# A change to a kernel

A Trainium2 kernel in raw Bass. Each change is traced through the code before it is run; then its result is given, and at the end why.

## The inputs

From the reference program:

~~~python
D_MODEL = 1024
BATCH = 1
SEQ = 1024
DEPTH = 1
DEC_BATCH = 8
DEC_SEQ = 8
PAST_LEN = 1024
PAGE_SIZE = 128
SB_HEADS = 8
SB_HEAD_DIM = 64
SB_WIDTH = SB_HEADS * SB_HEAD_DIM
Q_BLOCK = 128
SB_BIAS_INIT = -6.0
SSM_INNER = D_MODEL
SSM_HEAD_DIM = 64
SSM_HEADS = SSM_INNER // SSM_HEAD_DIM
SSM_GROUPS = 2
SSM_STATE = 128
CONV_WIDTH = 4
SSM_CHUNK = 128
CONV_DIM = SSM_INNER + 2 * SSM_GROUPS * SSM_STATE
PEER_HEADS = 8
PEER_KEYS = 128
PEER_EXPERTS = PEER_KEYS * PEER_KEYS
PEER_KEY_DIM = 256
PEER_TOPK = 16
PEER_TOKEN_BLOCK = 128
EPS = 1e-6
IN_SPLIT_SIZES = (SB_WIDTH, SB_WIDTH, SB_WIDTH, SSM_INNER, CONV_DIM, SSM_HEADS, D_MODEL, D_MODEL)
IN_PROJ_COLS = 3 * SB_WIDTH + SSM_INNER + CONV_DIM + SSM_HEADS + 2 * D_MODEL
kernel_name = 'hybrid_stickbreak_ssd_peer_decode_step'
~~~

The reference program's inputs, by name, type and shape:

~~~text
x_prompt: float32 [1, 1024, 1024]
x_sample: float32 [8, 8, 1024]
cache_k: float32 [1, 80, 128, 8, 64]
cache_v: float32 [1, 80, 128, 8, 64]
state_conv: float32 [1, 8, 3, 1536]
state_ssm: float32 [1, 8, 16, 64, 128]
page_table: int32 [8, 8]
c_prompt: float32 [1, 1024]
c_sample: float32 [8, 1024]
norm1_w: float32 [1, 1024]
norm2_w: float32 [1, 1024]
w_ada: float32 [1, 1024, 6144]
b_ada: float32 [1, 6144]
w_in: float32 [1, 1024, 6160]
sb_bias: float32 [1, 8]
conv_w: float32 [1, 4, 1536]
conv_b: float32 [1, 1536]
dt_bias: float32 [1, 16]
a_log: float32 [1, 16]
d_skip: float32 [1, 16]
ssm_norm_w: float32 [1, 1024]
w_br_attn: float32 [1, 512, 1024]
w_br_ssm: float32 [1, 1024, 1024]
w_out: float32 [1, 1024, 1024]
peer_w_query: float32 [1, 1024, 2048]
peer_keys1: float32 [1, 128, 128]
peer_keys2: float32 [1, 128, 128]
peer_u: float32 [1, 16384, 1024]
peer_v: float32 [1, 16384, 1024]
norm_f_w: float32 [1024]
~~~

## The kernel

This version passes the check below. Parts that the changes do not touch are left out, as marked.

~~~python
from contextlib import ExitStack, contextmanager
import numpy as np
import concourse.bass as bass
from concourse import mybir
ALU = mybir.AluOpType
ACT = mybir.ActivationFunctionType
AX = mybir.AxisListType
F32 = mybir.dt.float32
F16 = mybir.dt.float16
I32 = mybir.dt.int32
U32 = mybir.dt.uint32
P = 128
D = 1024
KC = D // P
SEQ = 1024
NSEQ = 8
LS = 8
TS = NSEQ * LS
T = SEQ + TS
SPLITS = ((0, 384), (384, 384), (768, 320))
NS = len(SPLITS)
HEADS, HD = 8, 64
AW = HEADS * HD
SH, SP_ = 16, 64
# ... lines 25 to 32 left out
TILES = SEQ // P
TP = (TILES + 1) * P
EH, TOPK, NK = 8, 16, 128
GRP = 4
NGRP = NK // GRP
TB = 32
TD = (TILES - 1) * P - TS
NTB = TD // TB
DSPLITS = ((0, TD // 2), (TD // 2, TD // 2))
ND = len(DSPLITS)
FULL = EH * TOPK
BLOCKS = 2
NROWS = BLOCKS * FULL
TILE_AT = tuple(range(TD, T, P)) + tuple(range(0, TD, P))
SUB = 16
# ... lines 48 to 54 left out
CH_Q, CH_K, CH_Z, CH_X, CH_G = 0, 4, 8, 16, 28
NCH = 44
RING = 4
MOD_FIRST = 2 * KC
NMOD = 6 * KC
C_ONE, C_NEG, C_NTRI, C_TRI, C_STRICT, C_ID, C_IOTA, C_BTRI, C_BSTRICT, C_SEQ, C_PAIR, C_SIDE = (
    0, 128, 256, 384, 512, 640, 768, 896, 960, 1024, 1032, 1096)
NCONST = 1098
W_N1, W_N2, W_NF, W_SSM, W_DSKIP, W_BADA, W_SB, W_CB, W_CW, W_DTB, W_AL = (
    0, 8, 16, 24, 32, 40, 88, 96, 108, 156, 172)
NPAR = 188
class Chain:
    def __init__(self, eng, sem, passed=None):
        self.eng, self.sem, self.passed, self.base, self.n = eng, sem, passed, 0, 0
    def mark(self, ins):
        self.n += 1
        ins.then_inc(self.sem, 1)
        return self.base + self.n
    def wait(self, count):
        self.eng.wait_ge(self.sem, count)
    def link(self, ins):
        self.wait(self.mark(ins))
    def link_apart(self, ins):
        self.link(ins)
        self.eng.sem_inc(self.passed, 1)
    @contextmanager
    def turns(self, i, count, per):
        start = self.base + self.n
        self.base, self.n = i * per + start, 0
        yield
        assert self.n == per, (self.n, per)
        self.base, self.n = start + count * per, 0
# ... lines 87 to 106 left out
def build(nc, a):
    with ExitStack() as top:
        taken = []
        def sem(name):
            taken.append(nc.alloc_semaphore(name=name))
            return taken[-1]
        def keep(name, shape, dt=F32):
            return top.enter_context(nc.sbuf_tensor(name, shape, dt))
        s = dict(
# ... lines 116 to 122 stand in the diff
            gain=keep("gain", [P, KC, 1 + NSEQ]),
            u_tops=keep("u_tops", [P, NK + 2 * EH]),
            v_tops=keep("v_tops", [P, NK]),
            units=keep("units", [P, 8]),
# ... lines 127 to 137 stand in the diff
                attend_phase(nc, a, s, sem)
            with nc.sbuf_tensor("y", [P, KC, T], F32) as s["y"]:
                ssd_phase(nc, a, s, sem)
                with nc.sbuf_tensor("x_again", [P, KC, T], F32) as s["x"]:
# ... lines 142 to 150 left out
        with nc.sbuf_tensor("h_parts", [P, 2, KC, T], F16) as s["h16"], \
                nc.sbuf_tensor("u_chunks", [P, 4, KC, P], F32) as s["u"], \
                nc.sbuf_tensor("u_parts", [P, 2, 4, KC, P], F16) as s["u16"]:
# ... lines 154 to 159 left out
class Norm:
    def __init__(self, nc, sem, name, src, squares, s, psum, chunks=KC, rstd=None):
        self.nc, self.src, self.sq, self.s, self.psum, self.chunks = nc, src, squares, s, psum, chunks
        self.rstd = s["rstd"] if rstd is None else rstd
        self.squared = sem(name + "_squared")
        self.added = sem(name + "_added")
        self.summed = sem(name + "_summed")
        self.meaned = sem(name + "_meaned")
        self.rooted = sem(name + "_rooted")
        self.scaled = sem(name + "_scaled")
    def square(self, act, k):
        act.activation(self.sq[:, k, :], self.src[:, k, :], ACT.Square).then_inc(self.squared, 1)
    def squares(self, act, loaded=None):
# ... lines 173 to 180 left out
        for i, (t0, n) in enumerate(SPLITS):
# ... lines 182 to 184 left out
    def add(self, dve, k):
# ... lines 186 to 188 left out
        total = self.sq[:, 0, :]
        dve.tensor_tensor(total, total, self.sq[:, k, :], ALU.add).then_inc(self.added, 1)
    def tensor(self, pe):
        ones = self.s["const"][:, C_ONE:C_ONE + P]
        pe.wait_ge(self.added, self.chunks - 1)
        for i, (t0, n) in enumerate(SPLITS):
            pe.matmul(self.psum[:, i, 0:n], ones, self.sq[:, 0, t0:t0 + n], start=True,
                      stop=True).then_inc(self.summed, 1)
# ... lines 197 to 200 left out
    def means(self, dve):
        for i, (t0, n) in enumerate(SPLITS):
            dve.wait_ge(self.summed, i + 1)
            dve.tensor_scalar(self.rstd[:, t0:t0 + n], self.psum[:, i, 0:n], 1.0 / (self.chunks * P), EPS,
                              ALU.mult, ALU.add).then_inc(self.meaned, 1)
        for i, (t0, n) in enumerate(SPLITS):
            dve.wait_ge(self.rooted, i + 1)
# ... lines 208 to 226 stand in the diff
        act.wait_ge(scaled, k + 1)
        act.activation(dst[:, k, 0:SEQ], dst[:, k, 0:SEQ], ACT.Identity, scale=s["gain"][:, k, 0:1],
                       bias=s["mod"][:, shift + k, 0:1])
class Sweep:
    def __init__(self, nc, ctx, sem, name, tops, ring, spare=()):
        self.tops, self.ring = tops, ring
        fresh = ring - len(spare)
        own = ctx.enter_context(nc.sbuf_tensor(name + "_sweep", [P, fresh, KC * P], F32)) if fresh else None
        self.buf = list(spare) + [own[:, r, :] for r in range(fresh)]
        self.loaded = [sem(f"{name}_sweep_in{r}") for r in range(ring)]
        self.swept, self.passed = sem(name + "_swept"), sem(name + "_sweep_passed")
    def load(self, pool, n, src):
        if n >= self.ring:
            pool.wait_ge(self.swept, n - self.ring + 1)
        pool.dma_start(self.buf[n % self.ring], src).then_inc(self.loaded[n % self.ring], 16)
    def load_turn(self, eng, turn, per, k, src):
        if not isinstance(turn, int) or turn * per + k >= self.ring:
            eng.wait_ge(self.swept, turn * per + (k - self.ring + 1))
        eng.dma_start(self.buf[k % self.ring], src).then_inc(self.loaded[k % self.ring], 16)
    def wait_loaded(self, eng, turn, per, k):
        eng.wait_ge(self.loaded[k % self.ring], turn * (16 * per // self.ring) + 16 * (k // self.ring + 1))
    def vector(self, dve, turn, per, k, first=0):
        self.wait_loaded(dve, turn, per, k)
        dve.sem_inc(self.passed, 1)
        n = turn * per + (first + k)
        out = self.tops[:, n:n + 1] if isinstance(n, int) else self.tops[:, bass.ds(n, 1)]
        dve.tensor_reduce(out, self.buf[k % self.ring], AX.X, ALU.max, apply_absolute_value=True).then_inc(self.swept, 1)
class Turned:
    FILLS = 2
    def __init__(self, nc, ctx, sem, name, a, s, sweep, banks):
        self.a, self.s, self.sweep, self.banks = a, s, sweep, banks
        self.rows = ctx.enter_context(nc.sbuf_tensor(name + "_rows", [P, 2, D], F32))
        self.turned, self.taken = sem(name + "_turned"), sem(name + "_turn_taken")
        self.stored = [sem(f"{name}_rows_out{r}") for r in range(2)]
    def load(self, pool, n, src):
        if n >= self.sweep.ring:
            pool.wait_ge(self.turned, (n - self.sweep.ring + 1) * self.FILLS)
        self.sweep.load(pool, n, src)
    def tensor(self, pe, turn, per, k, fill):
        at = k * self.FILLS + fill
        if fill == 0:
            self.sweep.wait_loaded(pe, turn, per, k)
        pe.wait_ge(self.taken, turn * (per * self.FILLS) + at + 1)
        bank = self.banks[at % len(self.banks)]
        src = self.sweep.buf[k % self.sweep.ring]
        for j in range(4):
            col = (fill * 4 + j) * P
            mm = pe.transpose(bank[:, j * P:(j + 1) * P], src[:, col:col + P], self.s["const"][:, C_ID:C_ID + P])
        mm.then_inc(self.turned, 1)
# ... lines 276 to 288 left out
    def begin(self, act):
        act.sem_inc(self.taken, len(self.banks))
        for r in range(2):
            act.sem_inc(self.stored[r], 16)
# ... lines 293 to 295 left out
class Scales:
    ROWS, N = 32, 3
    def __init__(self, nc, sb, sem, s, psum):
        self.s, self.ps = s, psum
        self.tops = sb("tops", [P, self.ROWS])
# ... lines 301 to 304 left out
        self.value = sb("scales", [P, 2 * self.N])
# ... lines 306 to 327 left out
    POWERS_LINKS = 5
# ... lines 329 to 333 left out
        mm = pe.matmul(bank, left(x), right(y), start=first and x == 0 and y == 0, stop=last and x == 1)
# ... lines 335 to 337 left out
        for q, (t0, n) in enumerate(SPLITS):
# ... lines 339 to 346 left out
def ada_phase(nc, a, s, sem):
    N = 1 + NSEQ
    GROUP = 4
    GROUPS = MOD_FIRST // GROUP
    with ExitStack() as ctx:
        ring = ctx.enter_context(nc.sbuf_tensor("ada_ring", [P, MOD_FIRST, KC, P], F32))
        cond = ctx.enter_context(nc.sbuf_tensor("cond", [P, KC, N], F32))
        rows = ctx.enter_context(nc.sbuf_tensor("mod_rows", [N, MOD_FIRST, P], F32))
        cond_act = s["cond_act"]
        mod_ps = ctx.enter_context(nc.psum_tensor("mod_ps", [N, GROUPS, 512], F32))
        turn_ps = ctx.enter_context(nc.psum_tensor("mod_turned", [P, MOD_FIRST, N], F32))
        sum_ps = ctx.enter_context(nc.psum_tensor("sum_ps", [P, NS, 512], F32))
        small_in = sem("small_in")
        x_in = [sem(f"x_in{k}") for k in range(2)]
        ada_in = [sem(f"ada_in{g}") for g in range(GROUPS)]
        cond_ready = sem("cond_ready")
# ... lines 363 to 369 stand in the diff
                def load_ada(groups):
                    for g in groups:
                        for c in range(g * GROUP, (g + 1) * GROUP):
                            sp.dma_start(ring[:, c, :, :], a["w_ada"][c]).then_inc(ada_in[g], 16)
# ... lines 374 to 376 left out
                load_ada(range(GROUPS // 2))
# ... lines 378 to 383 stand in the diff
                act.activation(cond_act[:, :, :], cond[:, :, :], ACT.Silu).then_inc(cond_ready, 1)
                norm.scalar(act, x_in)
                shifted(act, s, s["h"], 0, h_scaled)
            @block.tensor
            def _(pe):
# ... lines 389 to 402 left out
                for c in range(MOD_FIRST):
                    mm = pe.transpose(turn_ps[:, c, :], rows[:, c, :], s["const"][0:N, C_ID:C_ID + N])
                mm.then_inc(mod_turned, 1)
            @block.vector
            def _(dve):
                def copy_rows(g):
# ... lines 409 to 415 stand in the diff
                for g in range(GROUPS // 2, GROUPS):
# ... lines 417 to 430 stand in the diff
        next_unit = sb("next_unit", [P, 1])
        unit = sb("unit_in", [P, 1])
        wv = sb("wv", [P, KC, AW])
        wdt = sb("wdt", [P, KC, SH])
        stage = sb("stage", [P, 2, T])
        raw_p = sb("raw_p", [P, CW - 1 + SEQ])
# ... lines 437 to 439 left out
        tail = sb("tail", [P, 12, 1 + NSEQ, CW - 1])
# ... lines 441 to 447 stand in the diff
        staged = sem("proj_staged")
        stored = [sem(f"proj_stored{u}") for u in range(2)]
        raw_ready = sem("raw_ready")
        zeroed = sem("raw_zeroed")
        convolved = sem("convolved")
# ... lines 453 to 459 stand in the diff
        S_H, S_W = 0, 1
        h_hi, w_hi, h_split, w_split = sem("h_hi_in"), sem("w_hi_in"), sem("h_split_in"), sem("w_split_in")
        unit_ready = sem("unit_ready")
# ... lines 463 to 469 stand in the diff
            def _(pool):
                for n in range(SWEPT):
                    to_rows.load(pool, n, a["u"][n].rearrange("p k e -> p (k e)"))
                pool.wait_ge(sweep.swept, SWEPT)
                pool.wait_ge(to_rows.turned, SWEPT * Turned.FILLS)
                for n in range(V_TAIL):
                    at = V_STEPS + n
# ... lines 477 to 484 stand in the diff
                with sp.Fori(1, TURNS) as i:
# ... lines 486 to 491 stand in the diff
                sp.dma_start(a["v_out"][SEQ:T, :], s["v_tok"][0:TS, TILES, :]).then_inc(rows_out, 16)
                sp.wait_ge(convolved, 12)
                sp.dma_start(a["conv_out"], tail[:, :, :, :]).then_inc(rows_out, 16)
                sp.wait_ge(rows_out, 48)
                for u in range(2):
                    sp.wait_ge(stored[u], 16 * (NCH // 2 + 1))
# ... lines 498 to 621 left out
            def _(dve):
# ... lines 623 to 626 left out
                def largest(n, src):
                    link.mark(dve.tensor_reduce(scales.tops[:, n:n + 1], src, AX.X, ALU.max,
                                                apply_absolute_value=True))
# ... lines 630 to 698 left out
                def set_unit(i):
                    dve.wait_ge(banks_free, i * (RING * NS) + 2 * NS)
                    if isinstance(i, int) and i == 0:
                        link.link(dve.tensor_scalar(unit[:, :], next_unit[:, :], HD ** -0.5, None, ALU.mult))
                    else:
# ... lines 704 to 710 stand in the diff
                for k in range(KC):
                    dve.wait_ge(h_hi, k + 1)
                    rest(h16[:, 1, k, :], h[:, k, :], S_H, h16[:, 0, k, :], h_split)
                    if k < RING:
                        split(0, k)
                PER = 1 + 1 + Scales.POWERS_LINKS + 2
# ... lines 717 to 730 left out
                for t in range(TILES + 1):
# ... lines 732 to 735 left out
                    for k in range(4):
                        v_sweep.vector(dve, 0, PASS, t * 4 + k, V_STEPS)
STEPS = [(sp, kb, max(0, kb - 4 * sp) * P) for sp in range(2) for kb in range(4 * sp + 3, -1, -1)]
NSTEP = len(STEPS)
HALF = SEQ // 2
def attend_phase(nc, a, s, sem):
# ... lines 742 to 749 stand in the diff
        wgt = sb("wgt", [P, 2, HALF])
        out = sb("o_stage", [P, 2, HALF])
        bias_v = sb("bias_v", [P, 2])
        bias_a = sb("bias_a", [P, 2])
        NC_ = AW // P
# ... lines 755 to 759 left out
        ROWS = 2 * LS
# ... lines 761 to 786 left out
        chain = sem("sample_chain")
# ... lines 788 to 793 left out
        qk_in = [sem(f"qk_in{u}") for u in range(2)]
# ... lines 795 to 816 left out
        v_sweep = Sweep(nc, ctx, sem, "attend_v", s["v_tops"], 4)
# ... lines 818 to 826 left out
        with nc.Block() as block:
            @block.sync
            def _(sp):
                def load_pages(c, part):
                    for q in range(part * NSEQ // 2, (part + 1) * NSEQ // 2):
                        for j in range(NPAGE):
                            at = q * NPAGE + j
                            page = sp.value_load(pages[0:1, at:at + 1], min_val=0, max_val=POOL - 1)
                            part_of = slice(c, c + 1) if isinstance(c, int) else bass.ds(c, 1)
                            src = a["cache_k"][bass.ds(page, 1), :, part_of, :].rearrange("o p c k -> (o p) (c k)")
                            sp.dma_start(kp[:, q, j, :], src).then_inc(k_in[part], 16)
                def load(h, u):
                    row = h * HD if isinstance(h, int) else bass.ds(h * HD, HD)
# ... lines 840 to 847 stand in the diff
                sp.dma_start(qn[:, :, :], by_head[:, :, SEQ:T]).then_inc(q_in, 16)
                by_head = a["k_out"].rearrange("c (g d) t -> d (c g) t", g=2)
                sp.dma_start(kn[:, :, :], by_head[:, :, SEQ:T]).then_inc(q_in, 16)
                sp.wait_ge(pages_in, 16)
                load_pages(0, 0)
                with sp.Fori(1, HEADS // 2) as i:
                    for part in range(2):
                        sp.wait_ge(zp_done, i * 2 - 1 + part)
                        sp.sem_inc(k_passed, 1)
# ... lines 857 to 870 left out
                    pool.tensor_copy(v[:, u, :, :], s["v_tok"][:, 0:TILES, cols]).then_inc(v_ready, 1)
# ... lines 872 to 1277 left out
def ssd_phase(nc, a, s, sem):
    with ExitStack() as ctx:
        def sb(name, shape):
            return ctx.enter_context(nc.sbuf_tensor(name, shape, F32))
        def ps(name, cols):
            return ctx.enter_context(nc.psum_tensor(name, [P, cols], F32))
# ... lines 1284 to 1312 left out
        chain = sem("ssd_chain")
# ... lines 1314 to 1321 left out
        ring = sb("ada_rest", [P, RING, KC, P])
        HALF_RING = RING // 2
# ... lines 1324 to 1627 left out
                dve.tensor_tensor(s["mod"][:, MOD_FIRST:NMOD, :],
                                  y_ps[:, 0:(NMOD - MOD_FIRST) * (1 + NSEQ)].rearrange("p (c q) -> p c q", q=1 + NSEQ),
                                  offset.to_broadcast([P, NMOD - MOD_FIRST, 1 + NSEQ]), ALU.add).then_inc(mod_kept, 1)
# ... lines 1631 to 1657 left out
def add_gated(dve, link, dst, gate, src, src_sample, spare):
    for t0, ap in src:
        n = ap.shape[-1]
        dve.scalar_tensor_tensor(dst[:, t0:t0 + n], ap, gate[:, 0:1], dst[:, t0:t0 + n], ALU.mult, ALU.add)
    own = dst[:, SEQ:T].rearrange("p (q l) -> p q l", l=LS)
# ... lines 1663 to 1665 left out
def merge_phase(nc, a, s, sem):
    with ExitStack() as ctx:
        def sb(name, shape):
            return ctx.enter_context(nc.sbuf_tensor(name, shape, F32))
        NA = AW // P
        o = sb("o_all", [P, NA, T])
        wa = sb("wa", [P, 2, NA, P])
        wb = sb("wb", [P, 2, KC, P])
# ... lines 1674 to 1676 left out
        ps = ctx.enter_context(nc.psum_tensor("merge_ps", [P, 2 * NS, 512], F32))
        o_in = sem("o_in")
        br_in = [sem(f"br_in{u}") for u in range(2)]
        out_in = [sem(f"out_in{u}") for u in range(2)]
        y_ready, br_done, br_taken, parted = sem("y_ready"), sem("br_done"), sem("br_taken"), sem("parted")
        mix_done, mix_taken, x_out, h_scaled = sem("mix_done"), sem("mix_taken"), sem("x_out"), sem("h2_scaled")
        banks_taken, x_back = sem("banks_taken"), sem("x_back")
        chain = sem("merge_chain")
        y, h, x = s["y"], s["h"], s["x"]
# ... lines 1686 to 1692 stand in the diff
        sweep = Sweep(nc, ctx, sem, "merge", s["u_tops"], PASS)
        Q_PASS = 2
        query_sweep = Sweep(nc, ctx, sem, "merge_query", s["u_tops"], Q_PASS)
        turn_ps = ctx.enter_context(nc.psum_tensor("merge_turn_ps", [P, 2, 512], F32))
        to_rows = Turned(nc, ctx, sem, "merge", a, s, sweep, [turn_ps[:, b, :] for b in range(2)])
        with nc.Block() as block:
# ... lines 1699 to 1706 left out
            def _(sp):
                sp.dma_start(o[:, :, :], a["o"].rearrange("(c p) t -> p c t", p=P)).then_inc(o_in, 16)
                def branch(m, u):
                    sp.dma_start(wa[:, u, :, :], a["w_attn"][m]).then_inc(br_in[u], 16)
                    sp.dma_start(wb[:, u, :, :], a["w_ssm"][m]).then_inc(br_in[u], 16)
                    sp.dma_start(gates[:, u, 0, :], a["proj"][m + CH_G]).then_inc(br_in[u], 16)
                    sp.dma_start(gates[:, u, 1, :], a["proj"][m + (CH_G + KC)]).then_inc(br_in[u], 16)
# ... lines 1714 to 1720 left out
                for u in range(2):
                    sp.wait_ge(br_taken, (KC - 2 + u + 1) * NS)
                    sp.dma_start(wb[:, u, :, :], a["w_out"][u]).then_inc(out_in[u], 16)
                with sp.Fori(1, KC // 2) as i:
                    for u in range(2):
                        sp.wait_ge(mix_done, (i - 1) * (2 * NS) + (u + 1) * NS)
                        sp.dma_start(wb[:, u, :, :], a["w_out"][i * 2 + u]).then_inc(out_in[u], 16)
                sp.wait_ge(mix_taken, KC + 2)
                sp.dma_start(a["x_mid"], x[:, :, :]).then_inc(x_out, 16)
                sp.wait_ge(x_out, 16)
            @block.tensor
# ... lines 1732 to 1760 stand in the diff
                        pe.wait_ge(out_in[u], (i + 1) * 16)
                        pe.wait_ge(mix_taken, i * 2 + u + 1)
                        for j, (t0, n) in enumerate(SPLITS):
                            for k in range(KC):
                                mm = pe.matmul(ps[:, u * NS + j, 0:n], wb[:, u, k, :], h[:, k, t0:t0 + n],
                                               start=(k == 0), stop=(k == KC - 1))
                                if k in (1, 4) or k == 6 and j < NS - 1:
                                    turn_fill(i * 2 + (KC + u), 3 * j + (1, 4, 6).index(k))
                            mm.then_inc(mix_done, 1)
                norm.tensor(pe)
            @block.scalar
            def _(act):
                group[0].squares(act)
                group[1].squares(act)
                group[0].roots(act)
                group[1].roots(act)
                to_rows.begin(act)
                with act.Fori(0, KC) as i:
                    for at in range(PASS * Turned.FILLS):
                        to_rows.scalar(act, i, PASS, at // Turned.FILLS, at % Turned.FILLS, SWEPT)
                for m in range(KC):
                    for at in range(PASS * Turned.FILLS):
                        to_rows.scalar(act, KC + m, PASS, at // Turned.FILLS, at % Turned.FILLS, SWEPT)
# ... lines 1784 to 1792 left out
            def _(dve):
                link = Chain(dve, chain)
                def passing(step, *ks):
# ... lines 1796 to 1805 stand in the diff
                                                       rstds[g][:, :], ALU.mult, ALU.mult)
                        ins.then_inc(y_ready, 1)
                with dve.Fori(0, KC // 2) as i:
                    for u in range(2):
                        dve.wait_ge(br_in[u], (i + 1) * 64)
                        for j, (t0, n) in enumerate(SPLITS):
                            passing(i * 2 + u, *((0, 1), (2,), (3,))[j])
                            dve.wait_ge(br_done, i * (2 * NS) + u * NS + j + 1)
# ... lines 1814 to 1817 left out
                            ins.then_inc(banks_taken, 1)
                            dve.wait_ge(banks_taken, i * (2 * NS) + u * NS + j + 1 + NS)
                            dve.tensor_tensor(hm, hm, part[:, j, 0:n], ALU.add).then_inc(br_taken, 1)
                dve.wait_ge(x_back, 16)
                for m in range(KC):
# ... lines 1823 to 1830 left out
                    if m > 1:
                        norm.add(dve, m - 1)
                    for k in range(Q_PASS):
# ... lines 1834 to 1840 stand in the diff
            return ctx.enter_context(nc.sbuf_tensor(name, shape, dt))
        K2, NT, RQ, WIDE = 2 * EH, TILES + 1, 4, 2
# ... lines 1843 to 1851 left out
        scale_ps = ctx.enter_context(nc.psum_tensor("scale_ps", [P, 512], F32))
# ... lines 1853 to 1856 left out
        h_hi, h_split, chain = sem("h_hi"), sem("h_split"), sem("query_chain")
        wq_hi, wq_split = sem("wq_hi"), sem("wq_split")
        scales = Scales(nc, sb, sem, s, scale_ps)
        S_H, S_U, S_W = 0, 1, 2
        h, h16, u, u16, units = s["h"], s["h16"], s["u"], s["u16"], s["units"]
        BANK = ((0, 4), (4, 8), (8, 9))
        v_sweep = Sweep(nc, ctx, sem, "query_v", s["v_tops"], 2)
# ... lines 1864 to 1975 left out
                    def largest(k, src):
                        for t in range(BLOCKS):
                            ins = dve.max(s["row_top"][:, t, c, k:k + 8], src(t))
                        link.link(ins)
# ... lines 1980 to 2044 left out
GATE_UP = 4096.0
LOW = -3.0e38
A_BITS = 28
U_SCALE, DOT_UNIT, A_SCALE, A_UNIT, V_SCALE, V_UNIT, W_SCALE, Q_UNIT = range(8)
# ... lines 2049 to 2054 left out
def dots_phase(nc, a, s, sem):
    with ExitStack() as ctx:
        def sb(name, shape, dt=F32):
            return ctx.enter_context(nc.sbuf_tensor(name, shape, dt))
# ... lines 2059 to 2075 left out
        total = sb("total", [P, EH])
# ... lines 2077 to 2093 left out
        ps = ctx.enter_context(nc.psum_tensor("dot_ps", [P, ND, 512], F32))
        w_ps = ctx.enter_context(nc.psum_tensor("w_ps", [P, 4, 512], F32))
        pick_ps = ctx.enter_context(nc.psum_tensor("pick_ps", [P, 512], F32))
        side_ps = ctx.enter_context(nc.psum_tensor("side_ps", [P, 512], F32))
# ... lines 2098 to 2108 left out
        chain, passed = sem("dots_chain"), sem("dots_passed")
        scales = Scales(nc, lambda n, shape, dt=F32: sb(n + "_v", shape, dt), lambda n: sem(n + "_v"), s, side_ps)
# ... lines 2111 to 2495 left out
                        link.link(dve.tensor_reduce(scales.tops[:, 0:1], s["v_tops"][:, :], AX.X, ALU.max))
# ... lines 2497 to 2543 left out
def sums_phase(nc, a, s, sem):
    with ExitStack() as ctx:
        def sb(name, shape, dt=F32):
            return ctx.enter_context(nc.sbuf_tensor(name, shape, dt))
# ... lines 2548 to 2551 left out
        a16 = sb("act_parts", [P, 2, 2, GRP, TD], F16)
# ... lines 2553 to 2556 left out
        BANKS, HELD = 4, 4
        ps = ctx.enter_context(nc.psum_tensor("totals_ps", [P, BANKS + HELD, 512], F32))
# ... lines 2559 to 2562 left out
        w_in = [sem(f"wt_in{r}") for r in range(2)]
# ... lines 2564 to 2567 left out
        sum_done, sum_taken, chain = sem("sum_done"), sem("sum_taken"), sem("sums_chain")
        acc, units = s["acc"], s["units"]
        PER = KC * ND
        EVERY = PER // HELD
        MOVED = PER - HELD
        WORKED = NGRP - 2
# ... lines 2574 to 2579 left out
        ROWS_GATED = 4
        y_ready, y_out, dense_gated, rows_gated = (
# ... lines 2582 to 2587 stand in the diff
            return x_slots[k // 3][:, k % 3 * T:(k % 3 + 1) * T]
        def flat(x):
# ... lines 2590 to 2602 left out
        with nc.Block() as block:
# ... lines 2604 to 2648 left out
            def _(pe):
# ... lines 2650 to 2660 left out
                def total(g, r, i):
                    pe.wait_ge(v_split, g * GRP + GRP)
                    pe.wait_ge(a_split, g * GRP + GRP)
                    for m in range(KC):
                        for q, (t0, n) in enumerate(DSPLITS):
# ... lines 2666 to 2675 left out
                            mm.then_inc(sum_done, 1)
                            if isinstance(g, int) and g == LAST and m in (2, 3):
                                back(m * ND - 4 + q)
                pe.sem_inc(sum_done, PER)
# ... lines 2680 to 2693 stand in the diff
                    act.activation(v16[:, r, 0, j, :], v[:, r, j, :], ACT.Copy,
                                   scale=units[:, V_SCALE:V_SCALE + 1]).then_inc(v_hi, 1)
                def lead_a(g, r, j):
                    act.wait_ge(weighed, g * GRP + j + 1)
                    act.activation(flat(a16[:, r, 0, j, :]), w[:, r, :, j, :], ACT.Copy,
                                   scale=units[:, A_SCALE:A_SCALE + 1]).then_inc(a_hi, 1)
# ... lines 2700 to 2706 left out
                def parts(g, r, i):
                    act.wait_ge(sum_done, g * PER)
# ... lines 2709 to 2718 left out
                for b in range(BACKS):
                    act.wait_ge(back_done, b + 1)
                    x = back_ps.rearrange("p (k t) -> p k t", t=P)
# ... lines 2722 to 2735 stand in the diff
                link = Chain(dve, chain)
                def weigh(g, r, i, js):
                    for j in js:
                        if j == 0:
                            dve.wait_ge(w_in[r], i * 16 + 16)
# ... lines 2741 to 2772 left out
                def turn(g, r, i):
                    more = g < LAST
                    n, o, k = g + 1, 1 - r, i + r
                    rows = range(NROWS * g // WORKED, NROWS * (g + 1) // WORKED) if g < WORKED else ()
                    for m in range(KC):
# ... lines 2778 to 2787 left out
                        add(g, m)
                        if g == LAST:
# ... lines 2790 to 2797 stand in the diff
                    dve.wait_ge(held_taken, (k + 1) // 2)
                    dve.wait_ge(sum_taken, BANKS + LAST * MOVED + (k + 1) * ND - (k + 1) // 2)
                    to = acc[:, k, 0:TD]
                    dve.scalar_tensor_tensor(to, to, s["mod"][:, 5 * KC + k, 0:1], x_of(k)[:, 0:TD], ALU.mult,
                                             ALU.add).then_inc(dense_gated, 1)
                def gated_rows():
                    dve.wait_ge(back_taken, BACKS)
                    own = acc[:, :, SEQ:T].rearrange("p k (q l) -> p k q l", l=LS)
                    gate = s["mod"][:, 5 * KC:6 * KC, 1:].unsqueeze(3).to_broadcast([P, KC, NSEQ, LS])
                    link.mark(dve.tensor_tensor(own, own, gate, ALU.mult))
                    for k in range(KC):
                        to = acc[:, k, TD:SEQ]
                        dve.scalar_tensor_tensor(to, to, s["mod"][:, 5 * KC + k, 0:1], x_of(k)[:, TD:SEQ],
                                                 ALU.mult, ALU.add)
                    link.wait(link.base + link.n)
                    for k in range(KC):
# ... lines 2814 to 2825 stand in the diff
                link.link(dve.memset(acc[:, :, :], 0.0))
                dve.sem_inc(row_added, 1)
# ... lines 2828 to 2830 left out
                    if j > 0:
                        rest_a(0, 0, (j - 1,))
# ... lines 2833 to 2839 stand in the diff
                    dve.scalar_tensor_tensor(x, x, s["par"][:, W_NF + k:W_NF + k + 1], s["rstd"][:, :], ALU.mult,
                                             ALU.mult).then_inc(y_ready, 1)
            @block.gpsimd
            def _(pool):
                def fetch_row(n):
                    if n >= RR:
                        pool.wait_ge(row_added, n - RR + 1 + 1)
                    pool.indirect_dma_start(
                        row[n % RR], None, a["v"].rearrange("g p j d -> (g p j) d"),
# ... lines 2849 to 2854 stand in the diff
}
def chunked(w):
# ... lines 2857 to 2924 left out
~~~

## The check

Each version is built for the chip and then run in the instruction-level simulator with its race detector on. The run must end, and the outputs must be finite and agree with the reference within bounds. A version can fail by a data race, a semaphore race, a deadlock, NaN or inf, wrong values, a read of memory that it has not written, or a refusal by the build. The simulator fills memory that was never written with NaN and refuses most reads of bytes that still belong to an earlier tile. The race detector takes semaphore waits and drains, with what follows from them, as order. Queue order serves between TensorE's matmuls and transposes, except in the row-tile case below; on another engine it does not order a compute instruction's write after an earlier compute instruction's read, whatever the distance. It also counts as data races, when nothing orders them, two engines on one PSUM bank and 32-partition quadrant, reads included; two matmuls from different row tiles of one tiling mode into one bank and quadrant; and two Pool instructions in which different Q7 cores both read or both write the same 16 partitions, the cores being counted from each operand's start partition. A wait on an engine's compute instruction covers its earlier compute instructions. Most reads of SBUF or PSUM bytes last written under another tensor's name are refused, padding included.

## Change 1, to the kernel above

~~~diff
--- before.py
+++ after.py
@@ -116,7 +116,7 @@
             const=keep("const", [P, NCONST]),
             par=keep("par", [P, NPAR]),
             mod=keep("mod", [P, 48, 1 + NSEQ]),
-            h_top=keep("h_top", [P, 1]),
+            h_top=keep("h_top", [P, 2]),
             cond_act=keep("cond_act", [P, KC, 1 + NSEQ]),
             h=keep("h", [P, KC, T]),
             rstd=keep("rstd", [P, T]),
@@ -127,11 +127,13 @@
         )
         a["u_rows"] = nc.dram_tensor("tmp_u_rows", (NK, P, D), F32, kind="Internal").ap()
         with nc.sbuf_tensor("dt_tok", [P, TILES + 1, SH], F32) as s["dt_tok"]:
-            with nc.sbuf_tensor("x", [P, KC, T], F32) as s["x"], \
-                    nc.sbuf_tensor("squares", [P, KC, T], F32) as s["y"]:
-                ada_phase(nc, a, s, sem)
-            with nc.sbuf_tensor("v_tok", [P, TILES + 1, AW], F32) as s["v_tok"]:
-                project_phase(nc, a, s, sem)
+            with nc.sbuf_tensor("q", [HD, 2, SEQ], F32) as s["q"], nc.sbuf_tensor("k", [HD, 2, SEQ], F32) as s["k"], \
+                    nc.sbuf_tensor("v_tok", [P, TILES + 1, AW], F32) as s["v_tok"]:
+                with nc.sbuf_tensor("in_ring", [P, RING, KC, P], F32) as s["w_in"]:
+                    s["w_in_loaded"] = [sem(f"w_in{u}") for u in range(RING)]
+                    with nc.sbuf_tensor("x", [P, KC, T], F32) as s["x"]:
+                        ada_phase(nc, a, s, sem)
+                    project_phase(nc, a, s, sem)
                 nc.clear_and_free_semaphores(taken)
                 taken.clear()
                 nc.all_engine_barrier()
@@ -208,19 +210,27 @@
             r = self.rstd[:, t0:t0 + n]
             dve.reciprocal(r, r).then_inc(self.scaled, 1)
         dve.wait_ge(self.scaled, NS)
-def modulated(dve, link, s, src, dst, norm_w, shift, scale, scaled):
+def modulated(dve, link, s, src, dst, norm_w, shift, scale, scaled, bound=None):
     gain = s["gain"]
-    link(dve.tensor_scalar(gain[:, :, :], s["mod"][:, scale:scale + KC, :], 1.0, None, ALU.add))
+    link.link(dve.tensor_scalar(gain[:, :, :], s["mod"][:, scale:scale + KC, :], 1.0, None, ALU.add))
     w = s["par"][:, norm_w:norm_w + KC].unsqueeze(2).to_broadcast([P, KC, 1 + NSEQ])
-    link(dve.tensor_tensor(gain[:, :, :], gain[:, :, :], w, ALU.mult))
+    link.link(dve.tensor_tensor(gain[:, :, :], gain[:, :, :], w, ALU.mult))
     sh = s["mod"][:, shift:shift + KC, :]
+    if bound is not None:
+        link.mark(dve.tensor_reduce(bound[:, 0:1], gain[:, :, :].rearrange("p k q -> p (k q)"), AX.X, ALU.max,
+                                    apply_absolute_value=True))
+        link.link(dve.tensor_reduce(bound[:, 1:2], sh.rearrange("p k q -> p (k q)"), AX.X, ALU.max,
+                                    apply_absolute_value=True))
+        link.link(dve.tensor_scalar(bound[:, 0:1], bound[:, 0:1], D ** 0.5 * (1 + 2.0 ** -10), None, ALU.mult))
+        link.link(dve.tensor_tensor(bound[:, 0:1], bound[:, 0:1], bound[:, 1:2], ALU.max))
+        link.mark(dve.tensor_scalar(bound[:, 0:1], bound[:, 0:1], 2.0, None, ALU.mult))
     def per_seq(t):
         return t[:, :, 1:].unsqueeze(3).to_broadcast([P, KC, NSEQ, LS])
     for k in range(KC):
         dve.tensor_tensor(dst[:, k, :], src[:, k, :], s["rstd"][:, :], ALU.mult).then_inc(scaled, 1)
     dve.wait_ge(scaled, KC)
     own = dst[:, :, SEQ:T].rearrange("p k (s l) -> p k s l", l=LS)
-    link(dve.tensor_tensor(own, own, per_seq(gain), ALU.mult))
+    link.link(dve.tensor_tensor(own, own, per_seq(gain), ALU.mult))
     dve.tensor_tensor(own, own, per_seq(sh), ALU.add)
 def shifted(act, s, dst, shift, scaled):
     for k in range(KC):
@@ -363,7 +373,7 @@
         mod_summed, rows_ready, mod_turned = sem("mod_summed"), sem("mod_rows_ready"), sem("mod_turned")
         h_scaled = sem("h_scaled")
         chain = sem("ada_chain")
-        norm = Norm(nc, sem, "norm1", s["x"], s["y"], s, sum_ps)
+        norm = Norm(nc, sem, "norm1", s["x"], s["h"], s, sum_ps)
         with nc.Block() as block:
             @block.sync
             def _(sp):
@@ -378,6 +388,8 @@
                 for k in range(KC):
                     sp.dma_start(s["x"][:, k, :], a["x"][:, k, :]).then_inc(x_in[k * 2 // KC], 16)
                 load_ada(range(GROUPS // 2, GROUPS))
+                for u in range(RING):
+                    sp.dma_start(s["w_in"][:, u, :, :], a["w_in"][u]).then_inc(s["w_in_loaded"][u], 16)
             @block.scalar
             def _(act):
                 act.wait_ge(small_in, 48)
@@ -409,7 +421,7 @@
                     dve.wait_ge(mod_summed, g + 1)
                     dve.tensor_copy(rows[:, g * GROUP:(g + 1) * GROUP, :].rearrange("q c m -> q (c m)"),
                                     mod_ps[:, g, :]).then_inc(rows_ready, 1)
-                link = Chain(dve, chain).link
+                link = Chain(dve, chain)
                 for g in range(GROUPS // 2):
                     copy_rows(g)
                 norm.vector(dve)
@@ -417,14 +429,14 @@
                     copy_rows(g)
                 dve.wait_ge(mod_turned, 1)
                 offset = s["par"][:, W_BADA:W_BADA + MOD_FIRST].unsqueeze(2).to_broadcast([P, MOD_FIRST, N])
-                link(dve.tensor_tensor(s["mod"][:, 0:MOD_FIRST, :], turn_ps[:, :, :], offset, ALU.add))
-                modulated(dve, link, s, s["x"], s["h"], W_N1, 0, KC, h_scaled)
+                link.link(dve.tensor_tensor(s["mod"][:, 0:MOD_FIRST, :], turn_ps[:, :, :], offset, ALU.add))
+                modulated(dve, link, s, s["x"], s["h"], W_N1, 0, KC, h_scaled, s["h_top"])
 def project_phase(nc, a, s, sem):
     TURNS = NCH // RING
     with ExitStack() as ctx:
         def sb(name, shape):
             return ctx.enter_context(nc.sbuf_tensor(name, shape, F32))
-        ring = sb("in_ring", [P, RING, KC, P])
+        ring, w_in = s["w_in"], s["w_in_loaded"]
         w16 = ctx.enter_context(nc.sbuf_tensor("in_parts", [P, 2, RING, KC, P], F16))
         h16 = ctx.enter_context(nc.sbuf_tensor("h_parts_in", [P, 2, KC, T], F16))
         h_unit = sb("h_unit_in", [P, 1])
@@ -441,7 +453,6 @@
         ps = ctx.enter_context(nc.psum_tensor("in_ps", [P, 2 * NS, 512], F32))
         ps_v = ctx.enter_context(nc.psum_tensor("v_ps", [P, 512], F32))
         ps_dt = ctx.enter_context(nc.psum_tensor("dt_ps", [P, 512], F32))
-        w_in = [sem(f"w_in{u}") for u in range(RING)]
         wide_in = sem("wide_in")
         summed = sem("proj_summed")
         banks_free = sem("proj_banks_free")
@@ -453,7 +464,7 @@
         chain = sem("conv_chain")
         v_summed, v_taken = sem("v_summed"), sem("v_taken")
         dt_summed, dt_taken = sem("dt_summed"), sem("dt_taken")
-        rows_out = sem("rows_out")
+        rows_out, heads_in = sem("rows_out"), sem("first_heads_in")
         h = s["h"]
         scales = Scales(nc, lambda n, shape, dt=F32: ctx.enter_context(nc.sbuf_tensor(n + "_in", shape, dt)),
                         lambda n: sem(n + "_in"), s, ps_dt)
@@ -463,7 +474,7 @@
         PASS = 8
         LATE_SWEEP = CH_G // RING - CH_X // RING
         sweep = Sweep(nc, ctx, sem, "proj", s["u_tops"], 4, [s["rstd"][:, 0:KC * P]])
-        v_sweep = Sweep(nc, ctx, sem, "proj_v", s["v_tops"], 2, sweep.buf[1:3])
+        v_sweep = Sweep(nc, ctx, sem, "proj_v", s["v_tops"], 4, sweep.buf)
         to_rows = Turned(nc, ctx, sem, "proj", a, s, sweep, [ps_v[:, :]])
         with nc.Block() as block:
             @block.gpsimd
@@ -477,8 +488,6 @@
                     v_sweep.load(pool, n, a["v"][at // GRP, :, at % GRP, :])
             @block.sync
             def _(sp):
-                for u in range(RING):
-                    sp.dma_start(ring[:, u, :, :], a["w_in"][u]).then_inc(w_in[u], 16)
                 sp.dma_start(state[:, :, :, :], a["state_conv"]).then_inc(wide_in, 16)
                 sp.dma_start(wv[:, :, :], a["w_v"]).then_inc(wide_in, 16)
                 sp.dma_start(wdt[:, :, :], a["w_dt"]).then_inc(wide_in, 16)
@@ -486,6 +495,13 @@
                     for u in range(RING):
                         sp.wait_ge(w_split, (i - 1) * RING + u + 1)
                         sp.dma_start(ring[:, u, :, :], a["w_in"][i * RING + u]).then_inc(w_in[u], 16)
+                for u in range(2):
+                    sp.wait_ge(stored[u], 16 * (1 + CH_Z // 2))
+                for u in range(2):
+                    rows = slice(u * HD, (u + 1) * HD)
+                    sp.dma_start(s["q"][:, u, :], a["proj"][0, rows, 0:SEQ]).then_inc(heads_in, 16)
+                    sp.dma_start(s["k"][:, u, :], a["k_out"][0, rows, 0:SEQ]).then_inc(heads_in, 16)
+                sp.wait_ge(heads_in, 64)
                 sp.wait_ge(v_taken, 1 + TILES + 1)
                 vp = a["v_out"][0:SEQ, :].rearrange("(n p) c -> p n c", p=P)
                 sp.dma_start(vp, s["v_tok"][:, 0:TILES, :]).then_inc(rows_out, 16)
@@ -704,7 +720,7 @@
                         link.link(dve.tensor_copy(unit[:, :], next_unit[:, :]))
                     dve.sem_inc(unit_ready, 1)
                 link.link(dve.memset(scales.tops[:, :], 1.0))
-                largest(S_H, h[:, :, :].rearrange("p k t -> p (k t)"))
+                link.mark(dve.tensor_copy(scales.tops[:, S_H:S_H + 1], s["h_top"][:, 0:1]))
                 found(0)
                 scales.powers(dve, link.link, 0)
                 take_scales(0)
@@ -742,8 +758,7 @@
     with ExitStack() as ctx:
         def sb(name, shape):
             return ctx.enter_context(nc.sbuf_tensor(name, shape, F32))
-        q = sb("q", [HD, 2, SEQ])
-        k = sb("k", [HD, 2, SEQ])
+        q, k = s["q"], s["k"]
         v = sb("v", [P, 2, TILES, HD])
         soft = sb("soft", [P, 3, HALF])
         later = sb("later", [P, 2, HALF])
@@ -840,8 +855,8 @@
                     rows = slice(row, row + HD) if isinstance(h, int) else row
                     sp.dma_start(q[:, u, :], q_rows[rows, 0:SEQ]).then_inc(qk_in[u], 16)
                     sp.dma_start(k[:, u, :], k_rows[rows, 0:SEQ]).then_inc(qk_in[u], 16)
-                load(0, 0)
-                load(1, 1)
+                for u in range(2):
+                    sp.sem_inc(qk_in[u], 32)
                 sp.dma_start(pages[:, :], a["pages"]).then_inc(pages_in, 16)
                 sp.dma_start(qd[:, :, :], a["proj"][0:NC_, :, SEQ:T].rearrange("c p t -> p c t")).then_inc(q_in, 16)
                 by_head = a["proj"][0:NC_].rearrange("c (g d) t -> d (c g) t", g=2)
@@ -1686,7 +1701,7 @@
         HALF_C = KC // NG
         rstds = [s["rstd"], sb("rstd_group", [P, T])]
         group = [Norm(nc, sem, f"group{g}", y[:, g * HALF_C:(g + 1) * HALF_C, :],
-                      h[:, g * HALF_C:(g + 1) * HALF_C, :], s, ps[:, g * NS:(g + 1) * NS, :], HALF_C, rstds[g])
+                      h[:, g * HALF_C:(g + 1) * HALF_C, :], s, ps[:, NS:2 * NS, :], HALF_C, rstds[g])
                  for g in range(NG)]
         norm = Norm(nc, sem, "norm2", x, y, s, ps)
         PASS = 4
@@ -1732,29 +1747,35 @@
             def _(pe):
                 def turn_fill(step, at):
                     to_rows.tensor(pe, step, PASS, at // Turned.FILLS, at % Turned.FILLS)
-                group[0].tensor(pe)
-                group[1].tensor(pe)
+                def branch(i, u, norms=False):
+                    pe.wait_ge(br_in[u], (i + 1) * 64)
+                    for j, (t0, n) in enumerate(SPLITS):
+                        pe.wait_ge(banks_taken, i * (2 * NS) + u * NS + j + 1)
+                        for k in range(NA):
+                            pe.matmul(ps[:, j, 0:n], wa[:, u, k, :], o[:, k, t0:t0 + n],
+                                      start=(k == 0), stop=(k == NA - 1))
+                        turn_fill(i * 2 + u, j)
+                    if norms:
+                        group[0].tensor(pe)
+                        pe.wait_ge(group[0].meaned, NS)
+                        group[1].tensor(pe)
+                    if u == 0:
+                        pe.wait_ge(y_ready, KC)
+                    for j, (t0, n) in enumerate(SPLITS):
+                        for k in range(KC):
+                            mm = pe.matmul(ps[:, NS + j, 0:n], wb[:, u, k, :], y[:, k, t0:t0 + n],
+                                           start=(k == 0), stop=(k == KC - 1))
+                            if k == 3:
+                                turn_fill(i * 2 + u, NS + 2 * j)
+                        mm.then_inc(br_done, 1)
+                        if j < NS - 1:
+                            turn_fill(i * 2 + u, NS + 2 * j + 1)
                 pe.wait_ge(o_in, 16)
-                with pe.Fori(0, KC // 2) as i:
+                branch(0, 0, True)
+                branch(0, 1)
+                with pe.Fori(1, KC // 2) as i:
                     for u in range(2):
-                        pe.wait_ge(br_in[u], (i + 1) * 64)
-                        for j, (t0, n) in enumerate(SPLITS):
-                            pe.wait_ge(banks_taken, i * (2 * NS) + u * NS + j + 1)
-                            for k in range(NA):
-                                pe.matmul(ps[:, j, 0:n], wa[:, u, k, :], o[:, k, t0:t0 + n],
-                                          start=(k == 0), stop=(k == NA - 1))
-                            turn_fill(i * 2 + u, j)
-                        if u == 0:
-                            pe.wait_ge(y_ready, KC)
-                        for j, (t0, n) in enumerate(SPLITS):
-                            for k in range(KC):
-                                mm = pe.matmul(ps[:, NS + j, 0:n], wb[:, u, k, :], y[:, k, t0:t0 + n],
-                                               start=(k == 0), stop=(k == KC - 1))
-                                if k == 3:
-                                    turn_fill(i * 2 + u, NS + 2 * j)
-                            mm.then_inc(br_done, 1)
-                            if j < NS - 1:
-                                turn_fill(i * 2 + u, NS + 2 * j + 1)
+                        branch(i, u)
                 pe.wait_ge(br_taken, KC * NS)
                 with pe.Fori(0, KC // 2) as i:
                     for u in range(2):
@@ -1796,10 +1817,9 @@
                     for k in ks:
                         sweep.vector(dve, step, PASS, k, SWEPT)
                 dve.sem_inc(mix_taken, 2)
+                dve.sem_inc(banks_taken, NS)
                 for g in range(NG):
                     group[g].vector(dve)
-                    if g == 0:
-                        dve.sem_inc(banks_taken, NS)
                     for c in range(g * HALF_C, (g + 1) * HALF_C):
                         ins = dve.scalar_tensor_tensor(y[:, c, :], y[:, c, :],
                                                        s["par"][:, W_SSM + c:W_SSM + c + 1],
@@ -1834,7 +1854,7 @@
                         query_sweep.vector(dve, m, Q_PASS, k, NK)
                 norm.add(dve, KC - 1)
                 norm.means(dve)
-                modulated(dve, link.link, s, x, h, W_N2, 3 * KC, 4 * KC, h_scaled)
+                modulated(dve, link, s, x, h, W_N2, 3 * KC, 4 * KC, h_scaled)
 def query_phase(nc, a, s, sem):
     with ExitStack() as ctx:
         def sb(name, shape, dt=F32):
@@ -2582,6 +2602,10 @@
             sem("y_final"), sem("y_out"), sem("dense_gated"), sem("rows_gated"))
         squares = gl[:, :, :].rearrange("p j t -> p (j t)")[:, 0:3 * T].rearrange("p (r t) -> p r t", t=T)
         norm = Norm(nc, sem, "norm_f", acc, squares, s, ps[:, BANKS:BANKS + NS, :])
+        BY_POOL = 4
+        last_square = a16[:, 0, :, :, :].rearrange("p x j t -> p (x j t)").bitcast(F32)[:, 0:T]
+        def square_of(k):
+            return squares[:, 0, :] if k == 0 else last_square if k == KC - 1 else squares[:, 1 + (k + 1) % 2, :]
         x_slots = [v[:, 0, :, :].rearrange("p j d -> p (j d)"), w[:, 0, :, :, :].rearrange("p b e t -> p (b e t)"),
                    spare[:, :, :].rearrange("p r d -> p (r d)")]
         def x_of(k):
@@ -2680,14 +2704,17 @@
                 rounds(pe, total, 1)
                 pe.wait_ge(back_taken, BACKS)
                 pe.wait_ge(held_taken, NS)
-                pe.wait_ge(norm.added, KC - 2)
                 ones = s["const"][:, C_ONE:C_ONE + P]
-                for i, (t0, n) in enumerate(SPLITS):
-                    pe.matmul(norm.psum[:, i, 0:n], ones, squares[:, 0, t0:t0 + n], start=True, stop=False)
-                pe.wait_ge(norm.squared, KC)
-                for i, (t0, n) in enumerate(SPLITS):
-                    pe.matmul(norm.psum[:, i, 0:n], ones, squares[:, 1, t0:t0 + n], start=False,
-                              stop=True).then_inc(norm.summed, 1)
+                for k in (0, *range(BY_POOL + 1, KC)):
+                    if k == 0:
+                        pe.wait_ge(norm.added, BY_POOL)
+                    else:
+                        pe.wait_ge(norm.squared, k + 1)
+                    for i, (t0, n) in enumerate(SPLITS):
+                        mm = pe.matmul(norm.psum[:, i, 0:n], ones, square_of(k)[:, t0:t0 + n], start=(k == 0),
+                                       stop=(k == KC - 1))
+                        if k == KC - 1:
+                            mm.then_inc(norm.summed, 1)
             @block.scalar
             def _(act):
                 def lead_v(r, j):
@@ -2722,14 +2749,14 @@
                     k = slice(b % 2 * 4, (b % 2 + 1) * 4)
                     act.copy(big[b // 2][:, k, :], x).then_inc(back_taken, 1)
                 act.wait_ge(weighed, NGRP * GRP)
+                act.wait_ge(sum_done, NGRP * PER)
                 for k in range(KC):
                     if k < ROWS_GATED:
                         act.wait_ge(rows_gated, 1)
                     act.wait_ge(dense_gated, k + 1)
-                    if k > 2:
+                    if 2 < k < KC - 1:
                         act.wait_ge(norm.added, k - 2)
-                    act.activation(squares[:, 1 + (k + 1) % 2 if k else 0, :], acc[:, k, :],
-                                   ACT.Square).then_inc(norm.squared, 1)
+                    act.activation(square_of(k), acc[:, k, :], ACT.Square).then_inc(norm.squared, 1)
                 norm.roots(act)
             @block.vector
             def _(dve):
@@ -2790,8 +2817,6 @@
                             gated(m)
                             if m == ROWS_GATED:
                                 gated_rows()
-                            for k in range(2, m) if m == ROWS_GATED + 1 else (m - 1,) if m > ROWS_GATED + 1 else ():
-                                add_squares(k)
                 def gated(k):
                     if k == 0:
                         dve.wait_ge(x_in, 16 * KC)
@@ -2814,12 +2839,6 @@
                         to = acc[:, k, SEQ:T]
                         ins = dve.tensor_tensor(to, to, x_of(k)[:, SEQ:T], ALU.add)
                     ins.then_inc(rows_gated, 1)
-                def add_squares(k):
-                    dve.wait_ge(norm.squared, k)
-                    if k > 2:
-                        dve.wait_ge(norm.added, k - 2)
-                    total = squares[:, 0, :]
-                    dve.tensor_tensor(total, total, squares[:, 1 + k % 2, :], ALU.add).then_inc(norm.added, 1)
                 dve.sem_inc(sum_taken, BANKS)
                 link.mark(dve.tensor_tensor(sum_unit[:, :], units[:, A_UNIT:A_UNIT + 1],
                                             units[:, V_UNIT:V_UNIT + 1], ALU.mult))
@@ -2833,7 +2852,6 @@
                 rest_a(0, 0, (GRP - 1,))
                 for g in range(NGRP):
                     turn(g, g % 2, g // 2)
-                add_squares(KC - 1)
                 norm.means(dve)
                 for k in range(KC):
                     x = acc[:, k, :]
@@ -2849,6 +2867,12 @@
                         bass.IndirectOffsetOnAxis(s["row_v"][:, n:n + 1], axis=0)).then_inc(row_in[n % RR], 16)
                 for n in range(NROWS):
                     fetch_row(n)
+                total = square_of(0)
+                for k in range(1, BY_POOL + 1):
+                    pool.wait_ge(norm.squared, k + 1)
+                    if k > 1:
+                        pool.wait_ge(norm.added, k - 1)
+                    pool.tensor_tensor(total, total, square_of(k), ALU.add).then_inc(norm.added, 1)
 OUTS = {
     "y_out": (P, KC, T), "k_out": (4, P, T), "v_out": (T, AW), "conv_out": (P, 12, 1 + NSEQ, CW - 1),
     "ssm_out": (1 + NSEQ, NST, D),
~~~

### Trace

1. The diff, in order.
   - `h_top` grows to [P, 2].
   - `build` allocates `q`, `k`, `v_tok` and `in_ring` (with its `w_in` semaphores) outside `ada_phase`, and `squares` is gone.
   - `modulated` takes the Chain and an optional `bound`.
   - `norm1` squares into `s["h"]`. The ada sync queue loads `w_in` tiles 0..3.
   - Project takes `ring` and `w_in` from `s`. `v_sweep` gets four slots, all of `sweep.buf`. Heads 0 and 1 are loaded into `q`/`k` under `heads_in`. `tops[S_H]` is copied from `h_top`.
   - Attend replaces its first two loads by `sp.sem_inc(qk_in[u], 32)`.
   - Merge puts both group norms in PSUM banks NS..2*NS-1. The tensor queue runs the first `wa` matmuls and fills before the group norms. `banks_taken` gets its NS earlier.
   - Sums moves the square additions from vector to Pool and PE, with `last_square` inside `a16`.

2. Space in ada.
   - Kept tensors: 4392+752+1728+8+288+34816+4352+288+576+512+32 = 47744 B.
   - `dt_tok` 576, `q`+`k` 16384, `v_tok` 18432, `in_ring` 16384, `x` 34816.
   - Ada's own: 65536+288+8192 = 74016.
   - The sum is 208352 B against about 212992 usable (the Trainium skill's SBUF page: 224 KiB less 16 KiB of scratch). It fits with about 4,500 B left. Project also grows by 16384 B, but lines 437 to 439 are left out, so its total cannot be formed.

3. `norm1` squares in `h`. Does `dst[:, k, :]` overwrite squares that are still being read? The adds increment `added`, PE waits `added >= chunks - 1`, and its matmuls increment `summed`. `means` waits `summed` before `modulated` writes `h`. The matmul reads and the vector reads are both behind that chain, so it closes.

4. The bound. The two reduces write columns 0 and 1. The second is linked, and its wait covers the earlier marked one. The scaling and the max are linked in turn. The last doubling is only marked, but its reader is in the next Block. In value, a normalised element is at most sqrt(1024) = 32, so |h| <= 32·gain + |shift| <= 2·max of the two, which is a valid upper bound. In project, `link.mark` replaces a `largest` that also marked once, so chain counts stay equal. The looser bound costs a few bits of headroom in the fp16 split. How `found` and `powers` use it is left out.

5. `w_in` preload. The four DMAs increment `w_in_loaded[u]` by 16 each, as the removed ones did. The semaphores are in `taken`, which is cleared only after project. Tile `in_ring` stays open through both phases, so no other tensor owns its bytes.

6. `v_sweep` with four slots. Pool waits `sweep.swept >= SWEPT` and `turned >= SWEPT * FILLS` before the first v load, so both the vector and PE readers of all four buffers are finished. Load 4 waits `swept >= 1`, and the vector side waits 16·(k//4+1) on slot k%4. It is consistent.

7. First heads. The wait is `stored[u] >= 16 * (1 + 8 // 2)` = 80. The final wait is 16·(22+1), which gives 22 stores per slot plus one preset 16, so 80 means four stores per slot: channels 0..7, the q and k ones. The store lines are left out. `heads_in` reaches 64 after four DMAs and is waited on. Attend's `sem_inc(qk_in[u], 32)` equals the two DMAs' 32, and the phase boundary orders the data.

8. Merge PSUM. `group[0].tensor` writes banks 3..5. PE then waits `group[0].meaned >= NS`, so the vector reads are over before `group[1].tensor` writes them. `y_ready >= KC` stands behind the second group's means, so `wb` matmuls into banks 3..5 follow. Banks 0..2 are free for `wa`, since both group norms now use banks 3..5; `dve.sem_inc(banks_taken, NS)` comes first, so PE's waits for 1, 2, 3 pass. No bank conflict arises here.

9. Merge PE queue at `branch(0, 0, True)`, run by hand.
   - `o_in >= 16` and `br_in[0] >= 64` come from sync loads.
   - j=0: `banks_taken >= 1` is met, and the `wa` matmuls run.
   - Then `turn_fill(0, 0)` calls `to_rows.tensor(pe, 0, 4, 0, 0)`. `fill == 0` waits for sweep slot 0, filled by DMA.
   - Next comes `pe.wait_ge(self.taken, turn * (per * self.FILLS) + at + 1)` = `taken >= 1`.

   Who raises `taken` to 1? `begin` does: `act.sem_inc(self.taken, len(self.banks))`, by 2 in merge.

10. Where is `begin` in the scalar queue of merge? The unchanged lines read `group[0].squares(act)`, `group[1].squares(act)`, `group[0].roots(act)`, `group[1].roots(act)`, `to_rows.begin(act)`. The `to_rows.scalar` calls come after that, and they too need a filled bank. So `taken` is 0 until both `roots` have passed.

11. Can `roots` pass first? Its body lies in left-out lines, but its place is fixed by `means`. That writes `rstd` from PSUM with `.then_inc(self.meaned, 1)` and afterwards does `dve.wait_ge(self.rooted, i + 1)`, so the root works on the meaned value. Before writing, `means` waits `self.summed >= i + 1`, and `summed` comes only from `group[0].tensor(pe)`. In the new PE order that call stands after the loop over j, which contains `turn_fill(0, 0..2)`.

   The circle is:
   - PE waits for `taken` at its first fill.
   - Scalar waits in `group[0].roots` for `meaned`.
   - Vector waits in `group[0].means` for `summed`.
   - `summed` is behind PE's wait.

   In the old order both `tensor` calls preceded every `turn_fill`, so `begin` was reachable.

12. Could another queue raise this `taken`? The only printed increment is in `begin`, and it takes `act`. The Pool block is left out, but Pool's part in Turned is `load`, which waits on `turned` and increments nothing of `taken`. The dve lines printed before the group loop do `mix_taken` and `banks_taken` only. The circle holds on every schedule, since each of the three queues is in order.

13. Sums, briefly.
   - Squares: k=0 in slot 0, k=1, 3, 5 in slot 1, k=2, 4, 6 in slot 2, k=7 in `last_square`.
   - Scalar waits `added >= k-2` for k=3..6: k=5 needs 3 (square 3 added), k=6 needs 4 (square 4 added). PE reads 0 after `added >= 4`, then 5, 6, 7 by `squared >= k+1`.
   - Pool adds SBUF operands only, each after the previous `added`.
   - `last_square` needs T·4 = 4352 B of the 2·4·832·2 = 13312 B in `a16[:, 0]`, and `act.wait_ge(sum_done, NGRP * PER)` puts the last matmul readers behind it.

   Nothing fails here.

14. Weighing. The ada, project, attend and sums edits close as far as the printed lines go. The certain fault is in merge: `turn_fill` now runs ahead of the group norms while `to_rows.begin(act)` still follows `group[1].roots(act)`. The expected outcome is that PE, scalar and vector wait on each other for ever at the start of merge. Project's unformed space total is the only rival.

Verdict before the run: it deadlocks (chance of passing: 3 in 100).

### Result

The version deadlocked.

~~~text
DeadlockException: Deadlock detected!
simulate(): machine quiescent with 57 timeline(s) still parked — deadlock:
  core 0 I-13608: parked on SemWait { wait: SyncWait { sync_type: semaphore, id: 234, ant_name: Some("merge_turned"), wait_mode: sem_ge_imm, wait_value: Some(2), wait_reg: None }, receive_overhead_ns: 8 }
  core 0 I-13947: parked on SemWait { wait: SyncWait { sync_type: semaphore, id: 235, ant_name: Some("merge_turn_taken"), wait_mode: sem_ge_imm, wait_value: Some(1), wait_reg: None }, receive_overhead_ns: 29 }
  core 0 I-14580: parked on SemWait { wait: SyncWait { sync_type: semaphore, id: 209, ant_name: Some("group0_meaned"), wait_mode: sem_ge_imm, wait_value: Some(1), wait_reg: None }, receive_overhead_ns: 8 }
~~~

## Trying a fix

Steps 9 to 11 found this circle: `merge_turn_taken` at 1 is PE's first fill, `group0_meaned` at 1 the scalar root. Moving `begin` alone presets two banks, while fill 2 needs `taken >= 3`, behind both roots. The first branch's fills must therefore follow both group norms.

~~~diff
--- before.py
+++ after.py
@@ -1755,9 +1755,12 @@
                             pe.matmul(ps[:, j, 0:n], wa[:, u, k, :], o[:, k, t0:t0 + n],
                                       start=(k == 0), stop=(k == NA - 1))
-                        turn_fill(i * 2 + u, j)
+                        if not norms:
+                            turn_fill(i * 2 + u, j)
                     if norms:
                         group[0].tensor(pe)
                         pe.wait_ge(group[0].meaned, NS)
                         group[1].tensor(pe)
+                        for j in range(NS):
+                            turn_fill(i * 2 + u, j)
                     if u == 0:
                         pe.wait_ge(y_ready, KC)
~~~

PE now reaches both group sums without `taken`, so both means and roots can finish and `begin` runs before any fill needs it. The early `wa` matmuls stay ahead of the norms. Fill order and counts stay 0 to 7 per step, and no space is added. The remaining risk is a fault behind the deadlock, chiefly in the new Pool additions and `last_square` of sums, whose waits appear to close. Chance of passing: 86 in 100.

The patched version passed the check.

The pass confirms that the cycle is gone and, in the simulator, that the later phases run; it is no chip run. The patch cures the fault and drops no wait. It gives up all three early fills. "must therefore follow both group norms" is too strong: with `begin` in front, fills 0 and 1 could stay. "`begin` runs before any fill needs it" is false: PE may park at fill 0 until `begin`. That fill 2's credit stands behind both `roots` is inferred from the left-out body of `to_rows.scalar`.

## Why change 1 failed

The deciding rule comes from the code: each queue is parked on a count that only a later instruction of another parked queue raises. A chip would hang too, since the Trainium skill's page on debugging hangs names unsatisfiable semaphore waits as a cause (not run).

The trace in hindsight. Steps 9 to 11 decided it, and they hold. Step 11 rested on the left-out body of `roots`; the message's wait on a mean settles it. Step 7 rested on left-out store lines, and the patched version's pass settles them for the simulator; step 2 left project's space unformed, which change 1's own build and its run as far as merge had already settled. The trace did not work out that an early `begin` gives only 2 credits, so that fill 2, at 3, would still park ahead of the norms.

To carry over. When work on one queue is moved ahead of a producer, follow each wait in the moved work to the instruction that raises it and check that the raiser does not stand behind that producer's result. Count preset credits against the number of moved uses, here 2 credits for 3 fills.
